# A change to a kernel

A Trainium2 kernel in raw Bass. Each change is traced through the code before it is run; then its result is given, and at the end why.

## The inputs

From the reference program:

~~~python
D_MODEL = 1024
BATCH = 1
SEQ = 512
DEPTH = 2
HEAD_DIM = 64
N_HEADS = D_MODEL // HEAD_DIM
A_GROUPS = ((128, 1), (512, 4), (2048, 16))
A_HEADS_PER_GROUP = N_HEADS // 4
A_HEADS = A_HEADS_PER_GROUP * len(A_GROUPS)
B_HEADS = N_HEADS - A_HEADS
GRID_W = 64
NA_ROWS_MAX = 8
NA_COLS = 16
NA_QCOLS = 16
T5_BUCKETS = 32
T5_MAX_DIST = 1024
CONV_WIDTH = 31
N_EXPERTS = 16
N_GROUPS = 4
TOP_K = 2
D_EXPERT = 512
ALPHA = (2 * DEPTH) ** 0.25
BETA = (8 * DEPTH) ** -0.25
LN_EPS = 1e-5
NEG = -1e30
kernel_name = "hybrid_dilated_natten_conformer_moe_encoder"
_drawn_inputs = setup_inputs
def setup_inputs(seed: int = 0) -> dict:
    key = jax.random.key(seed)
    ks = jax.random.split(key, 24)
    f32 = jnp.float32
    d = D_MODEL
    n_even = (DEPTH + 1) // 2
    n_odd = DEPTH // 2
    def nrm(k, shape, scale):
        return jax.random.normal(k, shape, f32) * scale
    return {
        'x': nrm(ks[0], (BATCH, SEQ, d), 1.0),
        'w_in_attn': nrm(ks[1], (n_even, d, 3 * d), d ** -0.5),
        'w_out_attn': nrm(ks[2], (n_even, d, d), d ** -0.5 * BETA),
        'rel_bias': nrm(ks[3], (T5_BUCKETS, A_HEADS), 0.2),
        'rpb_2d': nrm(ks[4], (n_even, B_HEADS, 2 * NA_ROWS_MAX - 1, 2 * NA_COLS - 1), 0.2),
        'w_pw1': nrm(ks[5], (n_odd, d, 2 * d), d ** -0.5),
        'b_pw1': nrm(ks[6], (n_odd, 2 * d), 0.02),
        'w_dw': nrm(ks[7], (n_odd, CONV_WIDTH, d), CONV_WIDTH ** -0.5),
        'b_dw': nrm(ks[8], (n_odd, d), 0.02),
        'conv_ln_g': 1.0 + nrm(ks[9], (n_odd, d), 0.05),
        'conv_ln_b': nrm(ks[10], (n_odd, d), 0.02),
        'w_pw2': nrm(ks[11], (n_odd, d, d), d ** -0.5 * BETA),
        'b_pw2': nrm(ks[12], (n_odd, d), 0.02),
        'ln_mix_g': 1.0 + nrm(ks[13], (DEPTH, d), 0.05),
        'ln_mix_b': nrm(ks[14], (DEPTH, d), 0.02),
        'ln_ffn_g': 1.0 + nrm(ks[15], (DEPTH, d), 0.05),
        'ln_ffn_b': nrm(ks[16], (DEPTH, d), 0.02),
        'w_router': nrm(ks[17], (d, N_EXPERTS), d ** -0.5),
        'router_bias': nrm(ks[18], (N_EXPERTS,), 0.01),
        'w_gate': nrm(ks[19], (DEPTH, N_EXPERTS, d, D_EXPERT), d ** -0.5),
        'w_up': nrm(ks[20], (DEPTH, N_EXPERTS, d, D_EXPERT), d ** -0.5),
        'w_down': nrm(ks[21], (DEPTH, N_EXPERTS, D_EXPERT, d), D_EXPERT ** -0.5 * BETA),
    }
def setup_inputs(seed=0):
    import zlib
    import numpy as np
    out = dict(_drawn_inputs(seed))
    spreads = {}
    factors = {'rel_bias': 3.398,
     'rpb_2d': 3.16,
     'b_pw1': 8.0,
     'b_dw': 3.338,
     'conv_ln_b': 3.807,
     'b_pw2': 3.007,
     'conv_ln_g': 2.758}
    for name, (base, spread) in spreads.items():
        noise = np.random.default_rng([zlib.crc32(name.encode()), seed]).standard_normal(out[name].shape)
        drawn = base * np.exp(spread * noise) if base else spread * noise
        out[name] = __import__('jax').numpy.asarray(drawn.astype(out[name].dtype))
    for name, factor in factors.items():
        out[name] = (out[name] * factor).astype(out[name].dtype)
    return out
~~~

## The kernel

This version passes the check below. Parts that the changes do not touch are left out, as marked.

~~~python
import math
from contextlib import ExitStack
import numpy as np
import concourse.bass as bass
from concourse import mybir
F32 = mybir.dt.float32
BF16 = mybir.dt.bfloat16
I32 = mybir.dt.int32
ALU = mybir.AluOpType
ACT = mybir.ActivationFunctionType
X_AXIS = mybir.AxisListType.X
P = 128
D = 1024
SEQ = 512
NT = SEQ // P
KD = D // P
HD = 64
GRID_W = 64
NE = 16
NG = 4
EPG = NE // NG
DE = 512
# ... lines 23 to 29 stand in the diff
SCALE = HD ** -0.5
SLOTS = 6
CH = 4096
NOVER = SEQ * 2 // P - 1
# ... lines 34 to 88 left out
def trunk(nc, x, w_in_attn, w_out_attn, rel_bias, rpb_2d, w_pw1, b_pw1, w_dw, b_dw, conv_ln_g,
# ... lines 90 to 92 left out
    with ctx:
        def sb(name, shape, dt=F32):
            return ctx.enter_context(nc.sbuf_tensor(name, shape, dt))
# ... lines 96 to 98 left out
        x_tok = sb("x_tok", [P, NT, D])
        x_feat = sb("x_feat", [P, KD, SEQ])
        K4 = 1024
        arena = sb("arena", [P, 73 * 256])
        def at(kib, n):
            return arena[:, kib * 256:kib * 256 + n]
# ... lines 105 to 109 left out
        bias = at(48, (4 * NB0 + 8) * P)
# ... lines 111 to 123 left out
        ln_g = at(16, D)
        ln_b = at(20, D)
        xg = at(24, 2 * D).rearrange("p (b n) -> p b n", b=2)
        xgT = at(32, 2 * D).rearrange("p (b k n) -> p b k n", b=2, k=KD)
        y_sb = at(40, 2 * D).rearrange("p (b n) -> p b n", b=2)
        hid = at(48, DE)
        sig = at(50, DE)
        hidT = at(52, DE).rearrange("p (k n) -> p k n", k=KE)
# ... lines 132 to 145 stand in the diff
        cvec = at(42, 64)
        crow = at(43, 1024)
        vrow = at(47, P)
        odd_taps = at(48, 512)
        bpw2 = at(52, D)
        ident = sb("ident", [P, P])
        ones = sb("ones", [P, P])
# ... lines 153 to 155 left out
        slot_bf = sb("slot_bf", [P, P], BF16)
        small = sb("small", [P, 96])
        window = sb("window", [P, 4, NX])
        nmax = sb("nmax", [P, 64])
        psum_e = sb("psum_e", [P, 64])
        rinv = sb("rinv", [P, 64])
        wr = sb("wr", [P, KD, NE])
# ... lines 163 to 170 stand in the diff
        bias_dn = nc.dram_tensor("bias_dn", [16, 4 * HW], F32).ap()
        xs = [nc.dram_tensor(f"xs{n}", [SEQ, D], F32).ap() for n in range(2)]
        Y = [nc.dram_tensor(f"Y{n}", [2 * SEQ, D], F32).ap() for n in range(2)]
# ... lines 174 to 187 left out
        S = {n: sem(n) for n in (
            "x_in", "consts", "bucket_in", "rel_in", "rpb_in", "router_in", "preset", "bf_ready",
            "row_mm", "row_cp", "row_out", "row_rep", "rpb_out", "bias_in", "bias_n", "biases_in", "xf0_mm", "xf0_cp",
# ... lines 191 to 204 stand in the diff
               "o_y", "p_chain")
        class Layer:
            def __init__(self, l):
                self.l = l
# ... lines 209 to 213 left out
            def wait(self, eng, name, v, i=None, k=0):
                v = self.value(name, v)
                eng.wait_ge(self[name], v if i is None else i * k + v)
        L = [Layer(l) for l in range(2)]
# ... lines 218 to 235 left out
        NU = len(UNITS)
        LAG = 2
# ... lines 238 to 257 left out
        def t3(v, b):
            return v.rearrange("p (a b) -> p a b", b=b)
# ... lines 260 to 265 left out
        m0, m1, msk = small_buf(64), small_buf(64), small_buf(64)
        mtmp = small_buf(64)
        g01 = small_buf(8)
        gden = small_buf(4)
        posm = small_buf(64)
        pos_bf = small_buf(32, BF16)
        msk_bf = small_buf(32, BF16)
        meta = small_buf(2 * NT * NE, BF16)
        idx_f = small_buf(4 * NE)
        idx_a = small_buf(NE)
        idxg = small_buf(NE, I32)
        idxs = small_buf(NE, I32)
# ... lines 278 to 298 left out
        def item_views(n):
            kind, what = ITEMS[n][:2]
            bank = ps[n % 4][:, :]
# ... lines 302 to 327 left out
        def load(sp, c, src, kk=KD):
            if c >= SLOTS:
                sp.wait_ge(*reader_done(c - SLOTS))
            sp.dma_start(slot(c, kk), src).then_inc(w_full[c % SLOTS], 16)
# ... lines 332 to 335 left out
        def _(sp):
            sp.dma_start(x_tok[:, :, :], x[0].rearrange("(t p) d -> p t d", p=P)).then_inc(S["x_in"], 16)
# ... lines 338 to 341 left out
            def experts(l):
# ... lines 343 to 353 left out
                with sp.Fori(0, ROUNDS) as i:
                    for u in range(2):
                        n = 2 + u
                        for which in range(3):
                            c = base + 2 + 3 * n + which
                            if which == 2:
                                m.wait(sp, "dn_mm", 2 * (n - 2) + 2, i, 4)
                            else:
                                m.wait(sp, "gu_mm", 2 * (n - 1) + which + 1, i, 4)
# ... lines 363 to 369 left out
                m.wait(sp, "nover", 1)
                n = sp.value_load(nover_i[0:1, 0:1], min_val=0, max_val=NOVER)
                with sp.If(n > 0):
                    with sp.Fori(0, n) as j:
                        m.wait(sp, "o_idx", 1, j, 1)
                        sp.sem_inc(S["passed"], 1)
                        e = sp.value_load(over_e_i[0:1, 0:1], min_val=0, max_val=NE - 1)
                        for which in range(3):
                            if which:
                                m.wait(sp, "o_mm", which, j, 3)
                            dst = over_w.rearrange("p (k n) -> p k n", k=KE if which == 2 else KD)
                            sp.dma_start(dst, expert_w(e, which)).then_inc(m["o_w"], 16)
            experts(0)
            for c, col in enumerate((0, 1024, 512, 1536)):
                load(sp, CONV + c, pk(w_pw1[0])[:, :, col:col + 512])
# ... lines 385 to 390 stand in the diff
                return pe.matmul(out_, lhsT, rhs, start=first, stop=last)
            def to_features(t, m, mm_sem, cp_sem):
                for half in range(2):
                    n = 2 * t + half
# ... lines 395 to 399 left out
                    ins.then_inc(m[mm_sem], 1)
# ... lines 401 to 406 left out
            for n in range(NROW):
# ... lines 408 to 410 left out
                mm(ps[n % 2][0:12, 0:c1 - c0], rel_sb[:, :], bucket_sb[0:33, c0:c1]).then_inc(S["row_mm"], 1)
# ... lines 412 to 415 left out
            for n, (kind, what, c, col) in enumerate(ITEMS):
# ... lines 417 to 420 left out
                w, bank = slot(c), ps[n % 4]
# ... lines 422 to 441 left out
            def scores(u):
# ... lines 443 to 446 left out
                bank = 2 * (u % 2)
# ... lines 448 to 498 left out
            def mixer_out(l, src, c0, ready):
                m = L[l]
                def logits(t):
# ... lines 502 to 505 left out
                    ins.then_inc(m["logit_mm"], 1)
# ... lines 507 to 528 left out
            def routing(l):
                m = L[l]
                m.wait(pe, "mask", 1)
                mk = t3(msk_bf, NE)
                for t in range(NT):
                    for a in range(t):
                        mm(ps[0][:, t * NE:(t + 1) * NE], ones_bf[:, :], mk[:, a], a == 0, False)
                    mm(ps[0][:, t * NE:(t + 1) * NE], before_bf[:, :], mk[:, t], t == 0, True)
                for t in range(NT):
# ... lines 538 to 548 stand in the diff
                    par = e % 2
                    m.wait(pe, f"g_full{par}", 16 * (e // 2 + 1), i, 16)
                    if e > 0:
                        m.wait(pe, "xt_cpA", e, i, 2)
                        m.wait(pe, "xt_cpV", e, i, 2)
                    for half in range(2):
# ... lines 555 to 573 left out
                def down(e, i=None):
                    m.wait(pe, "ht_cp", e + 1, i, 2)
                    if e > 0:
                        m.wait(pe, "y_cpA", e, i, 2)
                        m.wait(pe, "y_cpV", e, i, 2)
                    c = base + (47 if e == 15 else 4 + 3 * e)
                    filled(pe, c, i)
                    for half in range(2):
# ... lines 582 to 584 left out
                        ins.then_inc(m["dn_mm"], 1)
# ... lines 586 to 607 left out
            def more_tiles(l):
                m = L[l]
                m.wait(pe, "nover", 1)
                m.wait(pe, "y_cpA", NE)
                m.wait(pe, "y_cpV", NE)
                n = pe.value_load(nover_i[0:1, 0:1], min_val=0, max_val=NOVER)
                om = ometa.rearrange("p (k t c) -> p k t c", k=2, t=NT)
                with pe.If(n > 0):
                    with pe.Fori(0, n) as j:
# ... lines 617 to 626 left out
                        for half in range(2):
                            m.wait(pe, "o_w", 16 * (half + 1), j, 48)
# ... lines 629 to 638 left out
                        for half in range(2):
                            for k in range(KE):
                                ins = mm(ps[5 + half][:, :], hidT[:, k, :],
                                         over_w.rearrange("p (k n) -> p k n", k=KE)[:, k, half * 512:(half + 1) * 512],
                                         k == 0, k == KE - 1)
# ... lines 644 to 650 stand in the diff
                for c in range(8):
                    ins = pe.transpose(ps[5][:, c * 32:c * 32 + NTAP], crow[0:NTAP, c * P:(c + 1) * P], ident[0:NTAP, 0:NTAP])
                ins.then_inc(S["cvec_mm"], 1)
                L[0].wait(pe, "xf2_cp", 2 * NT)
                def side_taps(c):
                    pe.wait_ge(S["u_ready"], c + 1)
# ... lines 657 to 666 stand in the diff
                        ch = CONV + 2 * (c // 4) + gate
                        if c % 4 == 0:
                            filled(pe, ch)
                        if c >= 2:
                            pe.wait_ge(S["u_ready"], c - 1)
                        for k in range(KD):
                            ins = mm(ps[2 * gate + c % 2][:, :], slot(ch)[:, k, (c % 4) * P:(c % 4 + 1) * P], x_feat[:, k, :],
# ... lines 674 to 678 left out
                for c in range(8):
                    pe.wait_ge(S["conv_done"], c + 1)
                    ins = mm(ps[4][:, :], ones[:, :], conv_o[:, c, :], c == 0, c == 7)
                ins.then_inc(S["csum_mm"], 1)
                for c in range(8):
                    pe.wait_ge(S["c_sq"], c + 1)
                    mm(ps[5][:, :], ones[:, :], csq[:, c % 2, :], c == 0, c == 7).then_inc(S["cvar_mm"], 1)
# ... lines 686 to 697 left out
        def _(act):
# ... lines 699 to 704 left out
            def features_copy(t, m, mm_sem, cp_sem):
                for half in range(2):
                    m.wait(act, mm_sem, 2 * t + half + 1)
                    copy(x_feat[:, 4 * half:4 * half + 4, t * P:(t + 1) * P],
                         ps[6 + half][:, :].rearrange("p (k n) -> p k n", k=4)).then_inc(m[cp_sem], 1)
# ... lines 710 to 723 left out
            act.dma_start(small[:, :], c_small).then_inc(S["consts"], 16)
# ... lines 725 to 760 left out
            for step in range(NU + LAG + 1):
                parts = parts_of(step - LAG) if LAG <= step < NU + LAG else []
                if parts:
                    part_copy(parts[0])
                if step < NU:
                    exponentials(step)
                for n in parts[1:]:
                    part_copy(n)
# ... lines 769 to 781 stand in the diff
                m.wait(act, "logit_mm", NT)
                act.activation(scores_s, ps[5][:, 0:NT * NE], ACT.Sigmoid).then_inc(m["score"], 1)
            def experts(l):
                m = L[l]
# ... lines 786 to 795 left out
                def hidden_copy(e, i=None):
                    m.wait(act, "ht_mm", e + 1, i, 2)
                    if e >= 1:
                        m.wait(act, "dn_mm", 2 * e, i, 4)
                    copy(hidT, ps[4][:, :].rearrange("p (k n) -> p k n", k=KE)).then_inc(m["ht_cp"], 1)
                def rows_out(e, i=None):
                    m.wait(act, "dn_mm", 2 * e + 1, i, 4)
# ... lines 803 to 808 stand in the diff
                hidden_copy(0)
                silu(1)
                rows_copy(2)
                rows_out(0)
# ... lines 813 to 832 left out
            def more_tiles(l):
                m = L[l]
                m.wait(act, "nover", 1)
                n = act.value_load(nover_i[0:1, 0:1], min_val=0, max_val=NOVER)
                with act.If(n > 0):
                    with act.Fori(0, n) as j:
                        m.wait(act, "o_mm", 1, j, 3)
# ... lines 840 to 851 stand in the diff
                copy(taps[:, :, 0:NTAP], ps[5][:, 0:256].rearrange("p (c n) -> p c n", c=8)[:, :, 0:NTAP])\
                    .then_inc(S["cvec_cp"], 1)
                act.wait_ge(S["act_chain"], 1)
                act.wait_ge(S["cvec_cp"], 1)
# ... lines 856 to 863 stand in the diff
                    diagonals(c)
                    act.wait_ge(S["pw1_mm"], 2 * c + 2)
                    if c >= 2:
                        act.wait_ge(S["u_ready"], c - 1)
                    act.activation(gsig[:, c % 2, :], ps[2 + c % 2][:, :], ACT.Sigmoid, bias=cvec[:, 8 + c:9 + c])\
                        .then_inc(S["gate_sig"], 1)
                for c in range(8):
                    act.wait_ge(S["c_dev"], c + 1)
                    if c >= 2:
                        act.wait_ge(S["cvar_mm"], c - 1)
                    act.activation(csq[:, c % 2, :], conv_o[:, c, :], ACT.Square).then_inc(S["c_sq"], 1)
                act.wait_ge(S["c_ve"], 1)
                act.activation(crstd, crstd, ACT.Sqrt).then_inc(S["c_std"], 1)
                for c in range(8):
                    act.wait_ge(S["c_z"], c + 1)
                    act.activation(conv_o[:, c, :], conv_o[:, c, :], ACT.Silu, bias=cvec[:, 32 + c:33 + c],
                                   scale=cvec[:, 24 + c:25 + c]).then_inc(S["c_act"], 1)
# ... lines 881 to 890 left out
        def _(dve):
            link = Chain(dve, S["dve_chain"])
            tt, ts, stt = dve.tensor_tensor, dve.tensor_scalar, dve.scalar_tensor_tensor
# ... lines 894 to 917 left out
            def logits(u):
                kind, j, t = UNITS[u]
                bank = 2 * (u % 2)
# ... lines 921 to 924 left out
                if kind == "dilated":
                    biased(lg[:, 0:512], ps[bank][:, :], bias0[:, j, (NT - 1 - t) * P:(2 * NT - 1 - t) * P], 2 * u)
                    biased(lg[:, 512:768], ps[bank + 1][:, 0:256], bias12[:, j, :], 2 * u + 1).then_inc(S["sc_read"], 1)
                    dve.wait_ge(S["sc_read"], u + 1)
                    dve.reduce_max(nmax[:, u:u + 1], mx[:, 2 * u:2 * u + 2], X_AXIS, negate=True).then_inc(S["nmax"], 1)
                else:
# ... lines 931 to 934 left out
                    tt(lg[:, 0:nk].rearrange("p (b r c) -> p b r c", r=8, c=16),
                       ps[bank][:, 0:nk].rearrange("p (b r c) -> p b r c", r=8, c=16), win, ALU.add).then_inc(S["sc_read"], 1)
                    dve.wait_ge(S["sc_read"], u + 1)
                    link(biased(lg[:, 0:nk], lg[:, 0:nk], bias_n[:, j, P * x0:P * x0 + nk], 2 * u))
                    ts(nmax[:, u:u + 1], mx[:, 2 * u:2 * u + 1], -1.0, None, ALU.mult).then_inc(S["nmax"], 1)
            def normalize(u):
                nk = P * key_blocks(u)
                dve.wait_ge(S["probs"], u + 1)
                link(dve.reciprocal(rinv[:, u:u + 1], psum_e[:, u:u + 1]))
                ts(probs[:, u % 4, 0:nk], probs[:, u % 4, 0:nk], rinv[:, u:u + 1], None, ALU.mult).then_inc(S["pnorm"], 1)
            for u in range(NU):
                logits(u)
# ... lines 947 to 961 stand in the diff
            def mixer(l):
                m = L[l]
                if l == 1:
                    dve.wait_ge(S["xres"], NT)
                else:
                    dve.wait_ge(S["res_in"], 16)
                for t in range(NT):
                    for half in range(2):
                        n = 2 * t + half
                        m.wait(dve, "mo_mm", n + 1)
                        row = x_tok[:, t, 512 * half:512 * (half + 1)]
                        if l == 0:
                            stt(row, x_res[:, t, 512 * half:512 * (half + 1)], ALPHA, ps[n % 4][:, :], ALU.mult, ALU.add).then_inc(m["mo_read"], 1)
                        else:
                            tt(row, ps[n % 4][:, :], row, ALU.add).then_inc(m["mo_read"], 1)
                    m.wait(dve, "mo_read", 2 * t + 2)
                    if t == 0:
                        m.wait(dve, "lnp_in", 32)
                    norm(t, m, "ln_ve", "ln_std", "ln_done", *((ln_g0, ln_b0) if l == 0 else (ln_g, ln_b)))
            def routing(l):
# ... lines 982 to 987 stand in the diff
                tt(q[:, :, 0:3], a[:, :, 0:3], a[:, :, 1:4], ALU.add)
                tt(q[:, :, 3:5], a[:, :, 0:2], a[:, :, 2:4], ALU.add)
                link(tt(q[:, :, 5:6], a[:, :, 0:1], a[:, :, 3:4], ALU.add))
                link(dve.reduce_max(gtop, q, X_AXIS))
                link(dve.reduce_max(gmax, t3(gtop, NG), X_AXIS))
                link(tt(t3(geq, NG), t3(gtop, NG), gmax.unsqueeze(2).broadcast_to([P, NT, NG]), ALU.is_equal))
                link(tt(t3(geq, NG), t3(geq, NG), on4(0, NG, NT), ALU.mult))
# ... lines 995 to 1003 left out
                link(tt(t3(ties, 16), t3(ties, 16), on4(4, 16, NT), ALU.mult))
                link(tt(beats, beats, ties, ALU.add))
                link(dve.reduce_sum(t3(rank, EPG), g4(beats), X_AXIS))
                ts(r0, rank, 0.0, None, ALU.is_equal)
                link(ts(r1, rank, 1.0, None, ALU.is_equal))
                for dst, r in ((m0, r0), (m1, r1)):
                    last = tt(g4(dst), by_group, t3(r, EPG).unsqueeze(2).broadcast_to([P, NT, NG, EPG]), ALU.mult)
# ... lines 1011 to 1016 stand in the diff
                link(dve.reduce_sum(g01[:, 4:8], t3(mtmp, NE), X_AXIS))
                link(tt(gden, g01[:, 0:4], g01[:, 4:8], ALU.add))
# ... lines 1019 to 1043 stand in the diff
                link(tt(tmp, tmp, f4[:, :, 0], ALU.add))
                link(tt(tmp, tmp, f4[:, :, 1], ALU.add))
                link(dve.tensor_copy(rows_in, tmp))
                tt(rows_out, tmp, f4[:, :, 2], ALU.add).then_inc(m[done], 1)
            def experts(l):
                m = L[l]
# ... lines 1050 to 1055 left out
                def hidden(e, i=None):
# ... lines 1057 to 1060 left out
                    tt(hid, ps[1][:, :], sig, ALU.mult).then_inc(m["hid"], 1)
                def rows_out(e, i=None):
                    m.wait(dve, "dn_mm", 2 * e + 2, i, 4)
                    if e >= 2:
                        m.wait(dve, f"s_done{e % 2}", 16 * (e // 2), i, 16)
                    dve.tensor_copy(y_sb[:, e % 2, 512:1024], ps[6][:, :]).then_inc(m["y_cpV"], 1)
# ... lines 1067 to 1087 left out
            def more_tiles(l):
                m = L[l]
                n = dve.value_load(nover_i[0:1, 0:1], min_val=0, max_val=NOVER)
                with dve.If(n > 0):
                    m.wait(dve, "s_done0", 16 * 8)
                    m.wait(dve, "gu_mm", 32)
                    m.wait(dve, "y_cpA", NE)
# ... lines 1095 to 1115 left out
                    parts = small[:, 36:52].rearrange("p (t c) -> p t c", t=NT)
# ... lines 1117 to 1120 left out
                    with dve.Fori(0, n) as j:
# ... lines 1122 to 1146 left out
                        tt(hid, ps[1][:, :], sig, ALU.mult).then_inc(m["o_cp"], 1)
# ... lines 1148 to 1150 left out
                        for half in range(2):
                            last = dve.tensor_copy(y_sb[:, 0, 512 * half:512 * (half + 1)], ps[5 + half][:, :])
                        last.then_inc(m["o_y"], 1)
# ... lines 1154 to 1170 stand in the diff
                def gated(c):
                    dve.wait_ge(S["gate_sig"], c + 1)
                    if c >= 3:
                        dve.wait_ge(S["side_mm"], c - 2)
                    stt(upad[:, c % 3, PAD:PAD + SEQ], ps[c % 2][:, :], cvec[:, c:c + 1], gsig[:, c % 2, :],
                        ALU.add, ALU.mult).then_inc(S["u_ready"], 1)
# ... lines 1177 to 1187 stand in the diff
                            ins = ts(sums[0], u[:, 0:SEQ], taps[:, c, 0:1], cvec[:, 16 + c:17 + c], ALU.mult, ALU.add)
                        elif j == 1:
                            if c >= 1:
                                dve.wait_ge(S["conv_done"], c)
                            ins = ts(sums[1], u[:, 1:1 + SEQ], taps[:, c, 1:2], None, ALU.mult)
                        else:
                            ins = stt(sums[j % 2], u[:, j:j + SEQ], taps[:, c, j:j + 1], sums[j % 2], ALU.mult, ALU.add)
                        ins.then_inc(S["tap"], 1)
                        n += 1
                    dve.wait_ge(S["side_mm"], c + 1)
                    dve.wait_ge(S["tap"], n - 1)
                    tt(sums[0], ps[6 + c % 2][:, :], sums[0], ALU.add).then_inc(S["tap"], 1)
                    n += 1
                    dve.wait_ge(S["tap"], n)
                    tt(sums[0], sums[0], odd_taps, ALU.add).then_inc(S["conv_done"], 1)
                dve.wait_ge(S["csum_mm"], 1)
                link(ts(cmean, ps[4][:, :], 1.0 / D, None, ALU.mult))
                for c in range(8):
                    tt(conv_o[:, c, :], conv_o[:, c, :], cmean, ALU.subtract).then_inc(S["c_dev"], 1)
                dve.wait_ge(S["cvar_mm"], 8)
                ts(crstd, ps[5][:, :], 1.0 / D, LN_EPS, ALU.mult, ALU.add).then_inc(S["c_ve"], 1)
                dve.wait_ge(S["c_std"], 1)
                link(dve.reciprocal(crstd, crstd))
                for c in range(8):
                    tt(conv_o[:, c, :], conv_o[:, c, :], crstd, ALU.mult).then_inc(S["c_z"], 1)
# ... lines 1213 to 1224 left out
        def _(pool):
# ... lines 1226 to 1231 left out
            pool.dma_start(bias_dn.rearrange("c n -> (c n)").rearrange("(o c n) -> o c n", o=1, c=16),
                           rpb_row[0:1, :].unsqueeze(1).broadcast_to([1, 16, 4 * HW])).then_inc(S["rpb_out"], 16)
# ... lines 1234 to 1240 left out
            pool.dma_start(bias.rearrange("p (b n) -> p b n", n=P), src).then_inc(S["biases_in"], 16)
            def norm_params(g, b, done, to_g=ln_g, to_b=ln_b):
                pool.dma_start(to_g, over_partitions(g)).then_inc(done, 16)
# ... lines 1244 to 1249 stand in the diff
                m = L[l]
                for t in range(NT):
                    m.wait(pool, "ln_done", t + 1)
                    pool.dma_start(xs[l][t * P:(t + 1) * P, :], x_tok[:, t, :]).then_inc(m["xs_st"], 16)
                norm_params(ln_ffn_g[l], ln_ffn_b[l], m["lnp2_in"])
# ... lines 1255 to 1257 left out
                def gather(e, at_e, i=None):
                    par = e % 2
                    if e >= 2:
                        m.wait(pool, "xt_mm", 2 * (e - 1), i, 4)
                        m.wait(pool, f"g_full{par}", 16 * (e // 2), i, 16)
                    column(idxg, at_e, curs[:, par:par + 1])
                    pool.sem_inc(S["passed"], 1)
                    pool.indirect_dma_start(
                        out=xg[:, par, :], out_offset=None, in_=xs[l],
                        in_offset=bass.IndirectOffsetOnAxis(ap=curs[:, par:par + 1], axis=0),
                        bounds_check=SEQ - 1, oob_is_err=False).then_inc(m[f"g_full{par}"], 16)
                def scatter(e, at_e, i=None):
                    par = e % 2
                    if e >= 2:
                        m.wait(pool, f"s_done{par}", 16 * (e // 2), i, 16)
                    column(idxs, at_e, curs[:, 2 + par:3 + par])
                    m.wait(pool, "y_cpA", e + 1, i, 2)
                    m.wait(pool, "y_cpV", e + 1, i, 2)
                    pool.sem_inc(S["passed"], 1)
                    pool.indirect_dma_start(
                        out=Y[l], out_offset=bass.IndirectOffsetOnAxis(ap=curs[:, 2 + par:3 + par], axis=0),
                        in_=y_sb[:, par, :], in_offset=None,
                        bounds_check=2 * SEQ - 1, oob_is_err=False).then_inc(m[f"s_done{par}"], 16)
                chain(pool.memset(xg, 0.0))
                m.wait(pool, "idx", 1)
                m.wait(pool, "xs_st", 16 * NT)
                gather(0, 0)
                gather(1, 1)
# ... lines 1286 to 1291 stand in the diff
                    for e in (2, 3):
                        gather(e + 2, i * 2 + (e + 2), i)
                        scatter(e, i * 2 + e, i)
# ... lines 1295 to 1299 left out
                with pool.If(n > 0):
                    with pool.Fori(0, n) as j:
                        m.wait(pool, "o_idx", 1, j, 1)
                        pool.sem_inc(S["passed"], 1)
                        pool.indirect_dma_start(
                            out=xg[:, 0, :], out_offset=None, in_=xs[l],
                            in_offset=bass.IndirectOffsetOnAxis(ap=curs[:, 4:5], axis=0),
                            bounds_check=SEQ - 1, oob_is_err=False).then_inc(m["o_gath"], 16)
                        m.wait(pool, "o_y", 1, j, 1)
                        pool.sem_inc(S["passed"], 1)
                        pool.indirect_dma_start(
                            out=Y[l], out_offset=bass.IndirectOffsetOnAxis(ap=curs[:, 5:6], axis=0),
                            in_=y_sb[:, 0, :], in_offset=None,
                            bounds_check=2 * SEQ - 1, oob_is_err=False).then_inc(m["o_scat"], 16)
# ... lines 1314 to 1319 stand in the diff
                    for v in (b_pw1, b_dw, conv_ln_g, conv_ln_b):
                        rows = v[0].rearrange("(r n) -> r n", n=P)
# ... lines 1322 to 1348 stand in the diff
def kernel(**inputs):
    import numpy as _np
    import concourse.bacc as _bacc
    from concourse import mybir as _mybir
# ... lines 1353 to 1364 left out
~~~

## The check

Each version is built for the chip and then run in the instruction-level simulator with its race detector on. The run must end, and the outputs must be finite and agree with the reference within bounds. A version can fail by a data race, a semaphore race, a deadlock, NaN or inf, wrong values, a read of memory that it has not written, or a refusal by the build. The simulator fills memory that was never written with NaN and refuses most reads of bytes that still belong to an earlier tile.

## Change 1, to the kernel above

~~~diff
--- before.py
+++ after.py
@@ -23,7 +23,7 @@
 KE = DE // P
 NTAP = 31
 PAD = NTAP // 2
-NPE = 5
+NPE = [5] * 7 + [10]
 ALPHA = 4 ** 0.25
 LN_EPS = 1e-5
 NEG = -1e30
@@ -132,14 +132,14 @@
         picks = at(0, 4096).bitcast(BF16).rearrange("p (t e n) -> p t e n", t=NT, e=NE)
         over_w = at(0, 4096)
         over_picks = at(54, 512).bitcast(BF16).rearrange("p (a t n) -> p a t n", a=2, t=NT)
-        yload = at(24, 4 * D).rearrange("p (b k n) -> p b k n", b=2, k=2)
+        yload = [at(kib, 2 * D).rearrange("p (k n) -> p k n", k=2) for kib in (24, 32, 0, 8)]
         rsm = at(56, 16 * 256)
         conv_o = at(0, 4096).rearrange("p (c n) -> p c n", c=8)
         NPAD = SEQ + 2 * PAD
         upad = at(24, 3 * 544).rearrange("p (b n) -> p b n", b=3)
         gsig = at(31, 2 * 512).rearrange("p (b n) -> p b n", b=2)
-        diag = at(63, 2 * NPE * P).rearrange("p (b j n) -> p b j n", b=2, j=NPE)
-        csq = at(69, 2 * 512).rearrange("p (b n) -> p b n", b=2)
+        diag = at(63, 2 * max(NPE) * P).rearrange("p (b j n) -> p b j n", b=2, j=max(NPE))
+        csq = at(24, 2 * 512).rearrange("p (b n) -> p b n", b=2)
         cmean = at(37, 512)
         crstd = at(39, 512)
         taps = at(41, 8 * 32).rearrange("p (c n) -> p c n", c=8)
@@ -163,8 +163,9 @@
         rb = sb("rb", [P, NE])
         mx = sb("mx", [P, 64])
         rel_sb = sb("rel_sb", [33, 12])
-        stats = sb("stats", [P, 2, 6])
-        mv = sb("mv", [P, 4])
+        stats = sb("stats", [P, NT, 2, 6])
+        mv = sb("mv", [P, NT, 5])
+        lnf = sb("lnf", [P, 2, KD])
         ps = [ctx.enter_context(nc.psum_tensor(f"ps{i}", [P, 512], F32)) for i in range(8)]
         bias_one = nc.dram_tensor("bias_one", [(4 * NB0 + 8) * RELW], F32).ap()
         bias_rep = nc.dram_tensor("bias_rep", [P, (4 * NB0 + 8) * RELW], F32).ap()
@@ -191,14 +192,15 @@
             "vg_mm", "vg_cp", "proj_mm", "proj_cpA", "proj_cpV", "scores", "sc_read", "nmax", "probs", "pnorm", "pT", "pT_cp",
             "pv", "evac", "res_in",
             "dve_chain", "pool_chain", "cvec_in", "cvec_mm", "cvec_cp", "pw1_mm", "gate_sig",
-            "u_ready", "conv_done", "csum_mm", "c_dev", "c_sq", "cvar_mm", "c_ve", "c_std",
+            "u_ready", "conv_done", "lnf_in", "csum_mm", "c_dev", "c_sq", "cvar_mm", "c_ve", "c_std",
             "c_z", "c_act", "diag", "side_mm", "tap", "bpw2_in", "xres", "store_out", "act_chain", "passed")}
         PER_LAYER = {
             "mo_mm": 8, "mo_read": 8, "ln_ve": NT, "ln_std": NT, "ln_done": NT, "xf_mm": 8, "xf_cp": 8, "lnp_in": 32,
-            "xs_st": 16 * NT, "lnp2_in": 32, "logit_mm": NT, "score": 1, "mask": 1, "pos_mm": 1, "picks": NT,
-            "idx_mm": 1, "idx": 1, "nover": 1, "g_full0": 128, "g_full1": 128, "s_done0": 128, "s_done1": 128,
+            "xs_st": 16 * NT, "lnp2_in": 32, "logit_mm": NT, "score": 1, "mask": 1, "pos_mm": 1, "picks": NG,
+            "idx_mm": NG, "idx": 2, "nover": 1, "g_full0": 128, "g_full1": 128, "s_done0": 128, "s_done1": 128,
             "xt_mm": 32, "xt_cpA": 16, "xt_cpV": 16, "gu_mm": 32, "silu": 16, "hid": 16, "ht_mm": 16, "ht_cp": 16,
-            "dn_mm": 32, "y_cpA": 16, "y_cpV": 16, "y_in0": 64, "y_in1": 64, "y_used": NT, "ln2_ve": NT,
+            "dn_mm": 32, "y_cpA": 16, "y_cpV": 16, "y_in0": 32, "y_in1": 32, "y_in2": 32, "y_in3": 32,
+            "x_scaled": NT, "y_all": 1, "ln2_rs": NT, "ln2_z": NT, "ln2_g": NT, "ln2_ve": NT,
             "ln2_std": NT, "ln2_done": NT, "xf2_mm": 8, "xf2_cp": 8}
         shared = {n: sem(n) for n in PER_LAYER}
         OWN = ("o_pick", "o_imm", "o_idx", "o_gath", "o_w", "o_mm", "o_tr", "o_silu", "o_cp", "o_scat", "o_chain",
@@ -385,6 +387,10 @@
             for c in range(2):
                 load(sp, CONV + 4 + c, kp(w_pw2[0])[:, :, c * 512:(c + 1) * 512])
             experts(1)
+            for t in range(NT):
+                L[1].wait(sp, "ln2_done", t + 1)
+                sp.dma_start(out[0].rearrange("(t p) d -> t p d", p=P)[t], x_tok[:, t, :]).then_inc(S["store_out"], 16)
+            sp.wait_ge(S["store_out"], 16 * NT)
         @block.tensor
         def _(pe):
             def mm(out_, lhsT, rhs, first=True, last=True):
@@ -538,11 +544,12 @@
                     ins = mm(ps[0][:, 4 * NE:5 * NE], ones_bf[:, :], mk[:, t], t == 0, t == NT - 1)
                 ins.then_inc(m["pos_mm"], 1)
                 mt = meta.rearrange("p (t e c) -> p t e c", t=NT, e=NE)
-                m.wait(pe, "picks", NT)
-                for e in range(NE):
-                    for t in range(NT):
-                        ins = mm(ps[1][:, 4 * e:4 * e + 4], picks[:, t, e, :], mt[:, t, e, :], t == 0, t == NT - 1)
-                ins.then_inc(m["idx_mm"], 1)
+                for g in range(NG):
+                    m.wait(pe, "picks", g + 1)
+                    for e in range(EPG * g, EPG * (g + 1)):
+                        for t in range(NT):
+                            ins = mm(ps[1][:, 4 * e:4 * e + 4], picks[:, t, e, :], mt[:, t, e, :], t == 0, t == NT - 1)
+                    ins.then_inc(m["idx_mm"], 1)
             def experts(l):
                 m, base = L[l], MOE[l]
                 def rows_T(e, i=None):
@@ -644,7 +651,7 @@
                         ins.then_inc(m["o_mm"], 1)
             def conv():
                 for t in range(NT):
-                    L[0].wait(pe, "ln2_done", t + 1)
+                    L[0].wait(pe, "ln2_z", t + 1)
                     to_features(t, L[0], "xf2_mm", "xf2_cp")
                 pe.wait_ge(S["cvec_in"], 16 * 5)
                 pe.transpose(ps[4][:, 0:40], vrow[0:40, :], ident[0:40, 0:40])
@@ -657,10 +664,10 @@
                     pe.wait_ge(S["diag"], c + 1)
                     if c >= 2:
                         pe.wait_ge(S["conv_done"], c - 1)
-                    for j in range(NPE):
-                        tap = NTAP - NPE + j
+                    for j in range(NPE[c]):
+                        tap = NTAP - NPE[c] + j
                         ins = mm(ps[6 + c % 2][:, :], diag[:, c % 2, j, :], upad[:, c % 3, tap:tap + SEQ],
-                                 j == 0, j == NPE - 1)
+                                 j == 0, j == NPE[c] - 1)
                     ins.then_inc(S["side_mm"], 1)
                 for c in range(8):
                     for gate in range(2):
@@ -769,13 +776,13 @@
                 done = step - LAG - 1
                 if done >= 0 and done % 2 == 1:
                     evacuate(done // 2)
-            def root(m, ve, std, n):
-                m.wait(act, ve, n)
-                act.activation(mv[:, 3:4], mv[:, 2:3], ACT.Sqrt).then_inc(m[std], 1)
+            def root(m, ve, std, t):
+                m.wait(act, ve, t + 1)
+                act.activation(mv[:, t, 3:4], mv[:, t, 2:3], ACT.Sqrt).then_inc(m[std], 1)
             def mixer(l):
                 m = L[l]
                 for t in range(NT):
-                    root(m, "ln_ve", "ln_std", t + 1)
+                    root(m, "ln_ve", "ln_std", t)
                     if t >= 1:
                         features_copy(t - 1, m, "xf_mm", "xf_cp")
                 features_copy(NT - 1, m, "xf_mm", "xf_cp")
@@ -803,6 +810,10 @@
                     if e >= 2:
                         m.wait(act, f"s_done{e % 2}", 16 * (e // 2), i, 16)
                     copy(y_sb[:, e % 2, 0:512], ps[5][:, :]).then_inc(m["y_cpA"], 1)
+                m.wait(act, "xs_st", 16 * NT)
+                m.wait(act, "xf_mm", 2 * NT)
+                for t in range(NT):
+                    act.activation(x_tok[:, t, :], x_tok[:, t, :], ACT.Copy, scale=ALPHA).then_inc(m["x_scaled"], 1)
                 rows_copy(0)
                 silu(0)
                 rows_copy(1)
@@ -840,12 +851,29 @@
                         act.activation(sig, ps[0][:, :], ACT.Silu).then_inc(m["o_silu"], 1)
             def moe_norm(l):
                 m = L[l]
+                m.wait(act, "y_all", 1)
                 for t in range(NT):
-                    root(m, "ln2_ve", "ln2_std", t + 1)
+                    for k in range(2):
+                        act.dma_start(yload[t][:, k, :], Y[l][k * SEQ + t * P:k * SEQ + (t + 1) * P, :])\
+                           .then_inc(m[f"y_in{t}"], 16)
+                def features(t):
+                    for half in range(2):
+                        m.wait(act, "xf2_mm", 2 * t + half + 1)
+                        for k in range(4 * half, 4 * half + 4):
+                            ins = act.activation(x_feat[:, k, t * P:(t + 1) * P], ps[6 + half][:, (k % 4) * P:(k % 4 + 1) * P],
+                                                 ACT.Identity, scale=lnf[:, 0, k:k + 1], bias=lnf[:, 1, k:k + 1])
+                        ins.then_inc(m["xf2_cp"], 1)
+                if l == 0:
+                    act.wait_ge(S["lnf_in"], 32)
+                for t in range(NT):
+                    root(m, "ln2_ve", "ln2_std", t)
+                    m.wait(act, "ln2_rs", t + 1)
+                    act.activation(x_tok[:, t, :], x_tok[:, t, :], ACT.Identity, scale=mv[:, t, 2:3], bias=mv[:, t, 4:5])\
+                       .then_inc(m["ln2_z"], 1)
                     if l == 0 and t >= 1:
-                        features_copy(t - 1, m, "xf2_mm", "xf2_cp")
+                        features(t - 1)
                 if l == 0:
-                    features_copy(NT - 1, m, "xf2_mm", "xf2_cp")
+                    features(NT - 1)
             def conv():
                 act.wait_ge(S["cvec_mm"], 1)
                 copy(cvec[:, 0:40], ps[4][:, 0:40]).then_inc(S["act_chain"], 1)
@@ -856,8 +884,8 @@
                 def diagonals(c):
                     if c >= 2:
                         act.wait_ge(S["side_mm"], c - 1)
-                    for j in range(NPE):
-                        tap = NTAP - NPE + j
+                    for j in range(NPE[c]):
+                        tap = NTAP - NPE[c] + j
                         ins = act.activation(diag[:, c % 2, j, :], ident[:, :], ACT.Copy, scale=taps[:, c, tap:tap + 1])
                     ins.then_inc(S["diag"], 1)
                 for c in range(8):
@@ -947,15 +975,17 @@
                 if u >= 1:
                     normalize(u - 1)
             normalize(NU - 1)
+            def moments(t, row, m, ve):
+                dve.bn_stats(stats[:, t, 0, :], row[:, 0:512])
+                link(dve.bn_stats(stats[:, t, 1, :], row[:, 512:1024]))
+                link(dve.bn_aggr(mv[:, t, 0:2], stats[:, t]))
+                ts(mv[:, t, 2:3], mv[:, t, 1:2], LN_EPS, None, ALU.add).then_inc(m[ve], 1)
             def norm(t, m, ve, std, done, g=ln_g, b=ln_b):
                 row = x_tok[:, t, :]
-                dve.bn_stats(stats[:, 0, :], row[:, 0:512])
-                link(dve.bn_stats(stats[:, 1, :], row[:, 512:1024]))
-                link(dve.bn_aggr(mv[:, 0:2], stats[:, :, :]))
-                ts(mv[:, 2:3], mv[:, 1:2], LN_EPS, None, ALU.add).then_inc(m[ve], 1)
+                moments(t, row, m, ve)
                 m.wait(dve, std, t + 1)
-                link(dve.reciprocal(mv[:, 2:3], mv[:, 3:4]))
-                link(ts(row, row, mv[:, 0:1], mv[:, 2:3], ALU.subtract, ALU.mult))
+                link(dve.reciprocal(mv[:, t, 2:3], mv[:, t, 3:4]))
+                link(ts(row, row, mv[:, t, 0:1], mv[:, t, 2:3], ALU.subtract, ALU.mult))
                 link(tt(row, row, g, ALU.mult))
                 tt(row, row, b, ALU.add).then_inc(m[done], 1)
                 m.wait(dve, done, t + 1)
@@ -982,6 +1012,9 @@
                 m = L[l]
                 g4 = lambda v: v.rearrange("p (t g i) -> p t g i", t=NT, g=NG)
                 pg = lambda v: v.rearrange("p (a i) -> p a i", i=EPG)
+                mt = meta.rearrange("p (t e c) -> p t e c", t=NT, e=NE)
+                parts = small[:, 36:52].rearrange("p (t c) -> p t c", t=NT)
+                link(dve.tensor_copy(mt, parts.unsqueeze(2).broadcast_to([P, NT, NE, 4])))
                 m.wait(dve, "score", 1)
                 link(tt(t3(sel, NE), t3(scores_s, NE), rb[:, :].unsqueeze(1).broadcast_to([P, NT, NE]), ALU.add))
                 a, q = pg(sel), t3(pairsum, 6)
@@ -1011,6 +1044,20 @@
                 link(last)
                 link(tt(msk, m0, m1, ALU.add))
                 dve.tensor_copy(msk_bf, msk).then_inc(m["mask"], 1)
+                link(ts(mt[:, :, :, 2], t3(m1, NE), float(SEQ), None, ALU.mult))
+                m.wait(dve, "pos_mm", 1)
+                link(stt(posm, ps[0][:, 0:64], 1.0, msk, ALU.add, ALU.mult))
+                link(dve.tensor_copy(pos_bf, posm))
+                def pick(g):
+                    e = slice(EPG * g, EPG * (g + 1))
+                    tt(picks[:, :, e, :], slot_bf[:, :].unsqueeze(1).unsqueeze(1).broadcast_to([P, NT, EPG, P]),
+                       t3(pos_bf, NE)[:, :, e].unsqueeze(3).broadcast_to([P, NT, EPG, P]), ALU.is_equal).then_inc(m["picks"], 1)
+                pick(0)
+                pick(1)
+                slots_to_rows(link, m, "idx_mm", "idx", ps[1][:, 0:4 * EPG], idx_f[:, 0:4 * EPG], EPG, idxg[:, 0:EPG],
+                              idxs[:, 0:EPG], idx_a[:, 0:EPG])
+                pick(2)
+                pick(3)
                 link(tt(mtmp, m0, scores_s, ALU.mult))
                 link(dve.reduce_sum(g01[:, 0:4], t3(mtmp, NE), X_AXIS))
                 link(tt(mtmp, m1, scores_s, ALU.mult))
@@ -1019,25 +1066,16 @@
                 link(dve.reciprocal(gden, gden))
                 link(tt(g01.rearrange("p (k t) -> p k t", k=2), g01.rearrange("p (k t) -> p k t", k=2),
                         gden.unsqueeze(1).broadcast_to([P, 2, NT]), ALU.mult))
-                mt = meta.rearrange("p (t e c) -> p t e c", t=NT, e=NE)
-                parts = small[:, 36:52].rearrange("p (t c) -> p t c", t=NT)
-                link(dve.tensor_copy(mt, parts.unsqueeze(2).broadcast_to([P, NT, NE, 4])))
-                link(ts(mt[:, :, :, 2], t3(m1, NE), float(SEQ), None, ALU.mult))
-                m.wait(dve, "pos_mm", 1)
-                link(stt(posm, ps[0][:, 0:64], 1.0, msk, ALU.add, ALU.mult))
-                link(dve.tensor_copy(pos_bf, posm))
-                for t in range(NT):
-                    tt(picks[:, t], slot_bf[:, :].unsqueeze(1).broadcast_to([P, NE, P]),
-                       t3(pos_bf, NE)[:, t].unsqueeze(2).broadcast_to([P, NE, P]), ALU.is_equal).then_inc(m["picks"], 1)
+                slots_to_rows(link, m, "idx_mm", "idx", ps[1][:, 4 * EPG:64], idx_f[:, 4 * EPG:64], NE - EPG, idxg[:, EPG:NE],
+                              idxs[:, EPG:NE], idx_a[:, EPG:NE], count=NG)
                 link(dve.tensor_copy(cnt, ps[0][:, 64:80]))
                 for j in range(3):
                     last = ts(ind[:, 16 * j:16 * (j + 1)], cnt, float(P * (j + 1)), None, ALU.is_gt)
                 link(last)
                 link(dve.reduce_sum(nov_f, ind, X_AXIS))
                 dve.tensor_copy(nover_i, nov_f).then_inc(m["nover"], 1)
-                slots_to_rows(link, m, "idx_mm", "idx", ps[1], idx_f, NE, idxg, idxs, idx_a)
-            def slots_to_rows(link, m, mm_sem, done, bank, f, n, rows_in, rows_out, tmp, j=None):
-                m.wait(dve, mm_sem, 1, j, 1)
+            def slots_to_rows(link, m, mm_sem, done, bank, f, n, rows_in, rows_out, tmp, j=None, count=1):
+                m.wait(dve, mm_sem, count, j, 1)
                 link(dve.tensor_copy(f, bank[:, 0:4 * n]))
                 f4 = t3(f, 4)
                 link(ts(tmp, f4[:, :, 3], -4096.0, 4096.0, ALU.mult, ALU.add))
@@ -1154,17 +1192,29 @@
                         m.wait(dve, "o_scat", 16, j, 16)
             def moe_norm(l):
                 m = L[l]
+                def gain(t):
+                    m.wait(dve, "ln2_z", t + 1)
+                    tt(x_tok[:, t, :], x_tok[:, t, :], ln_g, ALU.mult).then_inc(m["ln2_g"], 1)
+                def scale_and_shift(t):
+                    m.wait(dve, "ln2_std", t + 1)
+                    link(dve.reciprocal(mv[:, t, 2:3], mv[:, t, 3:4]))
+                    stt(mv[:, t, 4:5], mv[:, t, 0:1], -1.0, mv[:, t, 2:3], ALU.mult, ALU.mult).then_inc(m["ln2_rs"], 1)
                 for t in range(NT):
-                    par = t % 2
                     row = x_tok[:, t, :]
-                    m.wait(dve, f"y_in{par}", 32 * (t // 2 + 1))
-                    link(ts(yload[:, par, 0, :], yload[:, par, 0, :], g01[:, t:t + 1], None, ALU.mult))
-                    link(stt(row, row, ALPHA, yload[:, par, 0, :], ALU.mult, ALU.add))
-                    stt(row, yload[:, par, 1, :], g01[:, 4 + t:5 + t], row, ALU.mult, ALU.add).then_inc(m["y_used"], 1)
-                    m.wait(dve, "y_used", t + 1)
-                    if t == 0:
+                    m.wait(dve, "x_scaled", t + 1)
+                    m.wait(dve, f"y_in{t}", 32)
+                    if l == 1 and t == 0:
                         m.wait(dve, "lnp2_in", 32)
-                    norm(t, m, "ln2_ve", "ln2_std", "ln2_done")
+                    link(stt(row, yload[t][:, 0, :], g01[:, t:t + 1], row, ALU.mult, ALU.add))
+                    if t >= 1:
+                        scale_and_shift(t - 1)
+                    link(stt(row, yload[t][:, 1, :], g01[:, 4 + t:5 + t], row, ALU.mult, ALU.add))
+                    moments(t, row, m, "ln2_ve")
+                    if l == 1 and t >= 1:
+                        gain(t - 1)
+                scale_and_shift(NT - 1)
+                if l == 1:
+                    gain(NT - 1)
             def conv():
                 link(dve.memset(upad, 0.0))
                 dve.wait_ge(S["cvec_cp"], 1)
@@ -1177,11 +1227,11 @@
                 gated(0)
                 n = 0
                 for c in range(8):
-                    if c + 1 < 8:
-                        gated(c + 1)
                     u, sums = upad[:, c % 3, :], (conv_o[:, c, :], odd_taps)
                     dve.wait_ge(S["u_ready"], c + 1)
-                    for j in range(NTAP - NPE):
+                    for j in range(NTAP - NPE[c]):
+                        if j == 14 and c + 1 < 8:
+                            gated(c + 1)
                         if j >= 2:
                             dve.wait_ge(S["tap"], n - 1)
                         if j == 0:
@@ -1244,6 +1294,8 @@
                 pool.dma_start(to_b, over_partitions(b)).then_inc(done, 16)
             pool.wait_ge(S["scores"], NU)
             pool.dma_start(x_res, x[0].rearrange("(t p) d -> p t d", p=P)).then_inc(S["res_in"], 16)
+            for k, v in enumerate((ln_ffn_g[0], ln_ffn_b[0])):
+                pool.dma_start(lnf[:, k, :], v.rearrange("(p k) -> p k", p=P)).then_inc(S["lnf_in"], 16)
             pool.wait_ge(S["sc_read"], NU)
             norm_params(ln_mix_g[0], ln_mix_b[0], L[0]["lnp_in"], ln_g0, ln_b0)
             def moe(l):
@@ -1286,6 +1338,7 @@
                 for e in (0, 1):
                     gather(e + 2, e + 2)
                     scatter(e, e)
+                m.wait(pool, "idx", 2)
                 per, first = 4, chain.n
                 with pool.Fori(0, ROUNDS) as i:
                     chain.shift = i * per
@@ -1314,6 +1367,7 @@
                         m.wait(pool, "o_scat", 16, j, 16)
                 m.wait(pool, "s_done0", 16 * 8)
                 m.wait(pool, "s_done1", 16 * 8)
+                pool.sem_inc(m["y_all"], 1)
                 if l == 0:
                     pool.dma_start(crow[0:NTAP, :], w_dw[0]).then_inc(S["cvec_in"], 16)
                     at_row = 0
@@ -1322,27 +1376,24 @@
                         k = rows.shape[0]
                         pool.dma_start(vrow[at_row:at_row + k, :], rows).then_inc(S["cvec_in"], 16)
                         at_row += k
-                for t in range(NT):
-                    if t >= 2:
-                        m.wait(pool, "y_used", t - 1)
-                    for k in range(2):
-                        pool.dma_start(yload[:, t % 2, k, :], Y[l][k * SEQ + t * P:k * SEQ + (t + 1) * P, :])\
-                            .then_inc(m[f"y_in{t % 2}"], 16)
                 if l == 0:
                     pool.dma_start(bpw2, over_partitions(b_pw2[0])).then_inc(S["bpw2_in"], 16)
             moe(0)
-            L[0].wait(pool, "ln2_done", NT)
+            pool.wait_ge(S["bpw2_in"], 16)
+            L[0].wait(pool, "lnp2_in", 32)
+            link(pool.tensor_scalar(ln_b, ln_b, ALPHA, None, ALU.mult))
+            link(pool.tensor_tensor(bpw2, bpw2, ln_b, ALU.add))
+            link(pool.tensor_scalar(ln_g, ln_g, ALPHA, None, ALU.mult))
+            for t in range(NT):
+                L[0].wait(pool, "xf2_mm", 2 * t + 2)
+                link(pool.tensor_tensor(x_tok[:, t, :], x_tok[:, t, :], ln_g, ALU.mult))
+                pool.tensor_tensor(x_tok[:, t, :], x_tok[:, t, :], bpw2, ALU.add).then_inc(S["xres"], 1)
+            pool.wait_ge(S["xres"], NT)
             norm_params(ln_mix_g[1], ln_mix_b[1], L[1]["lnp_in"])
-            L[0].wait(pool, "xf2_mm", 2 * NT)
-            pool.wait_ge(S["bpw2_in"], 16)
-            for t in range(NT):
-                link(pool.tensor_scalar(x_tok[:, t, :], x_tok[:, t, :], ALPHA, None, ALU.mult))
-                pool.tensor_tensor(x_tok[:, t, :], x_tok[:, t, :], bpw2, ALU.add).then_inc(S["xres"], 1)
             moe(1)
             for t in range(NT):
-                L[1].wait(pool, "ln2_done", t + 1)
-                pool.dma_start(out[0].rearrange("(t p) d -> t p d", p=P)[t], x_tok[:, t, :]).then_inc(S["store_out"], 16)
-            pool.wait_ge(S["store_out"], 16 * NT)
+                L[1].wait(pool, "ln2_g", t + 1)
+                pool.tensor_tensor(x_tok[:, t, :], x_tok[:, t, :], ln_b, ALU.add).then_inc(L[1]["ln2_done"], 1)
 _INS = ['x', 'w_in_attn', 'w_out_attn', 'rel_bias', 'rpb_2d', 'w_pw1', 'b_pw1', 'w_dw', 'b_dw', 'conv_ln_g',
         'conv_ln_b', 'w_pw2', 'b_pw2', 'ln_mix_g', 'ln_mix_b', 'ln_ffn_g', 'ln_ffn_b', 'w_router', 'router_bias',
         'w_gate', 'w_up', 'w_down']
~~~

### Trace

1. Hunks in order.
- `NPE` becomes a list, 5 seven times and then 10; `yload` becomes four 8 KiB views at 24, 32, 0 and 8 KiB; `diag` grows; `csq` moves to 24 KiB.
- `stats` and `mv` become per token tile; `lnf` is new.
- Semaphores added: `lnf_in`, `y_in2`, `y_in3`, `x_scaled`, `y_all`, `ln2_rs`, `ln2_z`, `ln2_g`. `y_used` goes; `picks`, `idx_mm` and `idx` become 4, 4 and 2 per layer.
- SP stores the output. PE makes indices by expert group in `ps[1]`. ACT scales `x_tok`, loads `yload`, forms z and applies `lnf`.
- DVE: `moments`, routing reordered with split `slots_to_rows`, new `moe_norm`, `gated` moved to tap 14.
- Pool: `lnf` load, `y_all`, residual by gain and shift, last add in layer 1.

2. Space. `diag` is 2*10*128*4 = 10240 bytes from 63 KiB, ending at 73 KiB, the arena's end (73*256 words). It fits exactly. `csq` is 4096 bytes, 24 to 28 KiB, over `upad` (24 to 30.375 KiB). Could `csq` overwrite taps still being read? ACT waits `c_dev`; DVE reaches that after `csum_mm`, and PE issues csum only after `conv_done` 8. Each `conv_done` follows `side_mm` c+1 and all taps. Closed.

3. Convolution counts. Channels 0 to 6 run 26 taps on DVE, channel 7 runs 21, so j = 14 always occurs. `gated(1)` at channel 0 needs `gate_sig` 2, hence `pw1_mm` 4, with no `u_ready` wait for c < 2. At channel 3, `gated(4)` needs `side_mm` 2, met before `conv_done` 2. At channel 7 no `gated` runs. `n` counts taps only. `tap = NTAP - NPE[c] + j` starts at 26, or 21 for the last, complementing the DVE range. No circular wait among the printed lines.

4. `yload` at 0 and 8 KiB overlies `picks` and `over_w`. ACT loads after `y_all`, raised by Pool after both `s_done` waits and the `o_scat` wait of each overflow trip. Those follow `y_cpA`, `y_cpV` or `o_y`, and so the matmuls that read `over_w`, `xg` and `xgT`. Each `y_in{t}` gets two DMAs, 32 per layer, and its own semaphore. Ordered.

5. `x_scaled`: ACT rewrites `x_tok` after `xs_st` 64 and `xf_mm` 8, so the stores and the transposes have finished. DVE's mixer norm ended before `ln_done`, which preceded the stores. DVE waits `x_scaled` t+1 before its first `stt`. No collision.

6. The layer 0 norm. z = x*rstd - mean*rstd uses `mv` columns 2 and 4. Is column 2 overwritten before Sqrt reads it? `scale_and_shift` waits `ln2_std`, so no. `lnf` is filled under `lnf_in` 32 with feature p*8+k, matching the `pk` load of `w_pw1`; how `to_features` slices columns is left out. Pool forms z*(ALPHA*g) + (ALPHA*b + b_pw2), waiting `xf2_mm` 2t+2 per tile. That algebra is right, and `ln_g` is reloaded only after `xres` 4.

7. Routing on DVE. `meta` is filled at the top, column 2 is linked before `pick`, and PE reads it after `picks`. Each `pick(g)` writes experts 4g to 4g+3 for all four tiles, and PE waits `picks` g+1. The index data are complete for each group. Pool gathers experts 0 to 3 after `idx` 1 and waits `idx` 2 before the loop touches expert 4.

8. Bank use in that routing. PE writes `mm(ps[1][:, 4 * e:4 * e + 4], ...)` for all four groups, with `ins.then_inc(m["idx_mm"], 1)` per group. DVE issues `pick(0)`, `pick(1)`, then `slots_to_rows(... ps[1][:, 0:4 * EPG] ...)`, whose first lines are `m.wait(dve, mm_sem, count, j, 1)` with count 1 and `dve.tensor_copy(f, bank[:, 0:4 * n])`. Does any line keep PE out of `ps[1]` during this read?
- Group 0: PE waits `picks` 1, writes columns 0 to 15, `idx_mm` becomes 1.
- Group 1: PE waits only `picks` 2, which `pick(1)` raises before the DVE copy is issued, and then writes columns 16 to 31.
- DVE needs only `idx_mm` 1. A `pick` covers 4*4*128 = 2048 elements per partition, so group 0 may finish during `pick(1)`; both sides are then released at nearly the same moment.
- Groups 2 and 3 need `picks` 3 and 4, issued after the copy in DVE order, so group 1 is the exposed one.

9. Columns 0 to 15 and 16 to 31 are disjoint bytes, but both lie in one 2 KiB bank and in all four quadrants. The Trainium skill's PSUM page states that a TensorE write and a VectorE read of one bank and quadrant at once raise `PSUM_COLLISION`, disjoint columns included, and that guarding must be by bank. No wait orders the copy against group 1. The removed form waited for all 64 matmuls before DVE read the bank. The second call waits `count=NG`, 4, and is ordered.

10. Layer 1's tail. `gain` runs under `if l == 1`, so `ln2_g` rises by 4 in the whole kernel; `ln2_done` is likewise raised only by Pool after `moe(1)`. Both are shared names with `NT` per layer. If `value` adds one layer's count for layer 1, Pool's first `ln2_g` wait asks for 5, never reached, and SP's `ln2_done` wait hangs too. The body of `value` is left out, though the per-layer table suggests that offset.

11. Operands. Pool's new compute operands are all in SBUF. ACT reads PSUM and takes [P,1] scale and bias. ACT issues ordinary DMAs. All are legal.

12. Weighing. Step 8 is printed in full and arises in layer 0's routing; step 10 lies at the end of layer 1 and hangs on an unseen body. The bank conflict on `ps[1]` is the expected first failure, with a deadlock next in rank.

Verdict before the run: it fails with a data race (chance of passing: 10 in 100).

### Result

The version failed with a data race.

~~~text
PsumBankConflict: PSUM bank conflict (core 0): PE WRITE(ps1) and the earlier DVE READ(ps1) both use PSUM bank 1, partitions 0-31, and nothing orders them: the earlier instruction is DVE instruction #300 and engine PE is only synchronized with DVE instructions through #299.
Prior Instruction I-4126 : DVE TensorCopy wait:S[idx_mm]>=1 out=[dt.float32@arena_set+15392:[[18688, 128], [1, 16]]] in=[dt.float32@ps1_set:[[512, 128], [1, 16]]]  update:S[dve_chain]++1
Current Instruction I-1330 :  PE Matmult wait:S[picks]>=2 out=[dt.float32@ps1_set+16:[[512, 128], [1, 4]]] in=[dt.bfloat16@arena_set+30544:[[37376, 128], [1, 4]], dt.bfloat16@arena_set+512:[[37376, 128], [1, 128]]] start_tensor_calc=True stop_tensor_calc=False tile_size=(128, 128) tile_position=(0, 0) 
~~~

## Trying a fix

Step 8 found this: DVE TensorCopy (wait `idx_mm` 1) reads `ps[1]` while the PE Matmult (wait `picks` 2, offset +16) writes it. Group 1 needs a wait on `idx` 1. Step 10's layer counts also need repair: `ln2_g` and `ln2_done` rise only in layer 1.

~~~diff
--- before.py
+++ after.py
@@ -194,5 +194,6 @@
             "dve_chain", "pool_chain", "cvec_in", "cvec_mm", "cvec_cp", "pw1_mm", "gate_sig",
             "u_ready", "conv_done", "lnf_in", "csum_mm", "c_dev", "c_sq", "cvar_mm", "c_ve", "c_std",
-            "c_z", "c_act", "diag", "side_mm", "tap", "bpw2_in", "xres", "store_out", "act_chain", "passed")}
+            "c_z", "c_act", "diag", "side_mm", "tap", "bpw2_in", "xres", "store_out", "act_chain", "passed",
+            "ln2_g", "ln2_done")}
         PER_LAYER = {
             "mo_mm": 8, "mo_read": 8, "ln_ve": NT, "ln_std": NT, "ln_done": NT, "xf_mm": 8, "xf_cp": 8, "lnp_in": 32,
@@ -201,6 +202,6 @@
             "xt_mm": 32, "xt_cpA": 16, "xt_cpV": 16, "gu_mm": 32, "silu": 16, "hid": 16, "ht_mm": 16, "ht_cp": 16,
             "dn_mm": 32, "y_cpA": 16, "y_cpV": 16, "y_in0": 32, "y_in1": 32, "y_in2": 32, "y_in3": 32,
-            "x_scaled": NT, "y_all": 1, "ln2_rs": NT, "ln2_z": NT, "ln2_g": NT, "ln2_ve": NT,
-            "ln2_std": NT, "ln2_done": NT, "xf2_mm": 8, "xf2_cp": 8}
+            "x_scaled": NT, "y_all": 1, "ln2_rs": NT, "ln2_z": NT, "ln2_ve": NT,
+            "ln2_std": NT, "xf2_mm": 8, "xf2_cp": 8}
         shared = {n: sem(n) for n in PER_LAYER}
         OWN = ("o_pick", "o_imm", "o_idx", "o_gath", "o_w", "o_mm", "o_tr", "o_silu", "o_cp", "o_scat", "o_chain",
@@ -389,5 +390,5 @@
             experts(1)
             for t in range(NT):
-                L[1].wait(sp, "ln2_done", t + 1)
+                sp.wait_ge(S["ln2_done"], t + 1)
                 sp.dma_start(out[0].rearrange("(t p) d -> t p d", p=P)[t], x_tok[:, t, :]).then_inc(S["store_out"], 16)
             sp.wait_ge(S["store_out"], 16 * NT)
@@ -547,4 +548,6 @@
                 for g in range(NG):
                     m.wait(pe, "picks", g + 1)
+                    if g == 1:
+                        m.wait(pe, "idx", 1)
                     for e in range(EPG * g, EPG * (g + 1)):
                         for t in range(NT):
@@ -1195,5 +1198,5 @@
                 def gain(t):
                     m.wait(dve, "ln2_z", t + 1)
-                    tt(x_tok[:, t, :], x_tok[:, t, :], ln_g, ALU.mult).then_inc(m["ln2_g"], 1)
+                    tt(x_tok[:, t, :], x_tok[:, t, :], ln_g, ALU.mult).then_inc(S["ln2_g"], 1)
                 def scale_and_shift(t):
                     m.wait(dve, "ln2_std", t + 1)
@@ -1393,6 +1396,6 @@
             moe(1)
             for t in range(NT):
-                L[1].wait(pool, "ln2_g", t + 1)
-                pool.tensor_tensor(x_tok[:, t, :], x_tok[:, t, :], ln_b, ALU.add).then_inc(L[1]["ln2_done"], 1)
+                pool.wait_ge(S["ln2_g"], t + 1)
+                pool.tensor_tensor(x_tok[:, t, :], x_tok[:, t, :], ln_b, ALU.add).then_inc(S["ln2_done"], 1)
 _INS = ['x', 'w_in_attn', 'w_out_attn', 'rel_bias', 'rpb_2d', 'w_pw1', 'b_pw1', 'w_dw', 'b_dw', 'conv_ln_g',
         'conv_ln_b', 'w_pw2', 'b_pw2', 'ln_mix_g', 'ln_mix_b', 'ln_ffn_g', 'ln_ffn_b', 'w_router', 'router_bias',
~~~

DVE raises `idx` 1 after its copy out of `ps[1]` and needs only `idx_mm` 1 for it, so the new PE wait orders group 1 without a cycle. The two tail semaphores now count from zero, and their number is unchanged. The remaining risks are left-out lines: the feature order that `lnf` must match, and arena overlaps. Those could still hide a failure, though a pass is likelier. Chance of passing: 66 in 100.

The patched version failed with a data race.

~~~text
RaceCondition: Single-core race (core 0)
READ(arena) without proper synchronization with prior op WRITE(arena) which is DVE instruction #632, but this READ is only synchronized with DVE instructions through #631.
Prior Instruction I-4989 : DVE TensorScalarPtr wait:S[tap]>=208 out=[dt.float32@arena_set+3584:[[18688, 128], [1, 512]]] in=[dt.float32@arena_set+6708:[[18688, 128], [1, 512]], dt.float32@arena_set+10740:[[18688, 128], [1, 1]], dt.float32@arena_set+3584:[[18688, 128], [1, 512]]] op0=AluOpType.mult reverse0=False op1=AluOpType.add reverse1=False apply_transpose=False is_tensor_scalar_addr=False is_scalar_tensor_tensor=True is_tensor_tensor_scan=False negate_second_output=False  update:S[tap]++1
[cut]
~~~

### A second try, on top of the first

The first fault is gone; a second one that it hid now shows. The prior write, DVE #632, starts at word 3584 = 7*512, so it is `conv_o[:, 7, :]`. Its scalar at 10740 is `taps` base 10496 + 7*32 + 20: channel 7, j = 20. Seven channels of 26 taps and one add each leave n = 189; at j = 20 n is 209, hence the wait for 208, and afterwards 210. The cut hides the reader, but the add of `ps[6 + c % 2][:, :]` into `sums[0]` waits for only `n - 1` = 209. With 26 taps the last is odd and goes to `odd_taps`; `NPE` 10 leaves 21, so the last, even tap writes `sums[0]` itself. The add must wait for `n` there. Parity of `NPE[c]` supplies this and keeps the old wait for channels 0 to 6.

~~~diff
--- before.py
+++ after.py
@@ -1249,5 +1249,5 @@
                         n += 1
                     dve.wait_ge(S["side_mm"], c + 1)
-                    dve.wait_ge(S["tap"], n - 1)
+                    dve.wait_ge(S["tap"], n - NPE[c] % 2)
                     tt(sums[0], ps[6 + c % 2][:, :], sums[0], ALU.add).then_inc(S["tap"], 1)
                     n += 1
~~~

For channel 7 the wait becomes 210, which the j = 20 instruction itself raises, so no deadlock can follow; for the others it stays at n - 1. The final add already waits for every earlier tap and the first add. No count or space changes. What remains is unproven: the layer 1 tail, the `lnf` feature order and the left-out lines. Chance of passing: 77 in 100.

The patched version passed the check.

The run confirms the tap wait and, with it, the group 1 wait; the patched version was not run on a chip. Both patches cure their faults. The PE wait on `idx` 1 gives up overlap between group 1's matmuls and the index arithmetic after the copy; a wait on the copy alone would do. Moving `ln2_g` and `ln2_done` rests on the left-out body of `value`, and no run tested its need alone.

## Why change 1 failed

Two engines may not use one PSUM bank and quadrant at once, even at disjoint columns; that is the rule of the Trainium skill's PSUM page. Before the change, `idx_mm` rose once, after all 64 matmuls, and DVE read the bank after that.

The second fault has its own rule. On VectorE, a read of a running sum that VectorE wrote needs a wait or an explicit drain that covers the last instruction that wrote that sum. `n - 1` was enough while the tap count was even, because the last tap then wrote the other buffer, `odd_taps`, which the final add waits for at `n`. `NPE` 5 gave 26 taps for every channel; the change gave channel 7 an odd count and left the wait as it was.

For the bank pair, a chip would be harmed whenever the two overlap: the PSUM page measures `PSUM_COLLISION` and wrong data in the reader.

The trace in hindsight. The forecast was right. Steps 8 and 9 decided it, naming the exposed pair, group 1's write against the first index copy.

Step 3 is false in "`n` counts taps only": the add of `ps[6 + c % 2]` also raises `tap` and `n`, giving 27 per channel and 22 for channel 7. The step also checked that the two tap ranges complement each other, but not which buffer the last of 21 taps writes. It thereby missed the second fault, which the run of the first try showed.

Step 2 is inexact in saying that PE issues csum only after `conv_done` 8. Each csum matmul waits for `conv_done` c + 1 of its own channel; it is `csum_mm`, raised by the last of them, that follows `conv_done` 8. The conclusion of the step about `csq` holds.

Step 10 rested on the left-out body of `value`. Its hang was never seen: the first run stopped at the bank conflict, and the tries moved both counts before any run could reach them. It stays open. Step 6 left the `to_features` slicing open; the patched version passes with it.

To carry over. When one completion count over a PSUM bank is split into several so a reader can start early, check that no later group's matmul may write the same bank and quadrant during the read, even at other columns. When a loop over alternating buffers gets a new length, recount which buffer its last step writes and what the wait after it covers.
